# A change to a kernel

A Trainium2 kernel in raw Bass. Each change is traced through the code before it is run; then its result is given, and at the end why.

## The inputs

From the reference program:

~~~python
D_MODEL = 1024
BATCH = 1
SEQ = 256
DEPTH = 2
MEM_LEN = 256
GRID_W = 64
CHUNK = 128
Q_BLOCK = 128
EPS = 1e-6
GM_GROUPS = 4
GM_GROUP_DIM = 128
GM_WIDTH = GM_GROUPS * GM_GROUP_DIM
HEAD_DIM = 64
N_Q_HEADS = 8
N_KV_HEADS = 2
Q_PER_KV = N_Q_HEADS // N_KV_HEADS
ATT_WIDTH = N_Q_HEADS * HEAD_DIM
KV_WIDTH = N_KV_HEADS * HEAD_DIM
ROPE_THETA = 10000.0
MIX_WIDTH = GM_WIDTH + ATT_WIDTH
IN_WIDTH = 2 * GM_WIDTH + ATT_WIDTH + 2 * KV_WIDTH
SPLITS = (GM_WIDTH, 2 * GM_WIDTH, 2 * GM_WIDTH + ATT_WIDTH, 2 * GM_WIDTH + ATT_WIDTH + KV_WIDTH)
X_HEADS = 4
X_HEAD_DIM = D_MODEL // X_HEADS
N_EXPERTS = 16
EC_FACTOR = 2
EXPERT_FF = 1024
RWKV_HEADS = 8
RWKV_HEAD_DIM = 64
RWKV_DIM = RWKV_HEADS * RWKV_HEAD_DIM
DECAY_LORA = 64
ICLR_LORA = 64
GATE_LORA = 128
LNX_EPS = 64e-5
MLA_HEADS = 8
QK_NOPE_DIM = 64
QK_ROPE_DIM = 32
V_HEAD_DIM = 64
Q_LORA_RANK = 256
KV_LORA_RANK = 128
NEG_INF = -1e30
FFN_DIM = 2816
CONV_WIDTH = 3
NORM_EPS = 1e-6
MAX_POS_OFFSET = 1024
def setup_inputs(seed=0):
    out = dict(first_inputs(seed))
    for name, value in second_inputs(seed + 1).items():
        if name != "x":
            out[name + "_2"] = value
    return out
def setup_inputs(seed=0):
    import zlib
    import numpy as np
    out = dict(_drawn_inputs(seed))
    spreads = {}
    factors = {'xattn_norm_g': 4.088,
     'attn_norm_2': 2.767,
     'iclr_base_2': 2.971,
     'lnx_w_2': 6.483,
     'lnx_b_2': 6.608,
     'q_norm_2': 8.0,
     'kv_norm_2': 7.12,
     'conv_b_2': 3.676,
     'final_norm_2': 7.883,
     'ffn_norm_2': 2.969}
    for name, (base, spread) in spreads.items():
        noise = np.random.default_rng([zlib.crc32(name.encode()), seed]).standard_normal(out[name].shape)
        drawn = base * np.exp(spread * noise) if base else spread * noise
        out[name] = jnp.asarray(drawn.astype(out[name].dtype))
    for name, factor in factors.items():
        out[name] = (out[name] * factor).astype(out[name].dtype)
    return out
~~~

## The kernel

This version passes the check below. Parts that the changes do not touch are left out, as marked.

~~~python
import math
import numpy as np
import concourse.bass as bass
from concourse import mybir
from concourse.alu_op_type import AluOpType as ALU
F32 = mybir.dt.float32
F32R = mybir.dt.float32r
I32 = mybir.dt.int32
U32 = mybir.dt.uint32
ACT = mybir.ActivationFunctionType
AX = mybir.AxisListType
P = 128
D = 1024
KD = D // P
T = 256
NT = T // P
L = 2
EPS = 1e-6
BANK = 512
GM_W, GM_G = 512, 4
NQ, NKV, HD = 8, 2, 64
# ... lines 22 to 24 left out
RW = 512
PAIRS = RW // P
# ... lines 27 to 29 left out
SHIFT_TILES = 14
QL, KVL, PE_D, NOPE = 256, 128, 32, 64
MH = 8
QKD = NOPE + PE_D
LAT = QL + KVL + PE_D
FFN = 2816
NF = FFN // P
NUP = NF // 2
LNX_EPS = 64e-5
SLOTS = 6
SLAB = 4096
class Slab:
    def __init__(self, slot, landed, held):
        self.slot, self.landed, self.held = slot, landed, held
def ring_plan(slabs):
    landed, held = [0] * SLOTS, [0] * SLOTS
    plan = []
    for s, n in slabs:
        landed[s] += 16 * n
        plan.append(Slab(s, landed[s], held[s]))
# ... lines 50 to 53 left out
H_IN, H_OUT, H_XQ, H_XO, HALVES1 = 0, 7, 11, 15, 19
LANDED1_LAYER = [n + 16 * E for n in LANDED1]
HELD1_LAYER = [n + E for n in HELD1]
SG_SLOT = SLOTS - 1
NDN = -(-NF // 4)
# ... lines 59 to 64 stand in the diff
    at = 0
    for name, width in (("ident", P), ("head_sum", P), ("ones", P), ("cos1", NT * HD // 2), ("sin1", NT * HD // 2),
                        ("iota_row", T), ("iota_col", NT), ("expert_diag", E), ("causal", P),
                        ("low16", P), ("up16", P), ("low32x", P), ("up32", P), ("up32d", P),
                        ("scan", T), ("freq", PE_D // 2), ("eps", 64), ("neg_half", 1), ("kk_eps", 1),
# ... lines 70 to 77 left out
        at, width = CONST_COLS[name]
# ... lines 79 to 108 left out
def _layout(items):
    cols, at = {}, 0
    for name, width in items:
        cols[name] = (at, width)
# ... lines 113 to 121 left out
for late, cols in ((LATE1, PAR1), (LATE2, PAR2)):
    cols.update((name, (SOON + at, width)) for name, (at, width) in late.items())
NPAR = SOON + max(NLATE1, NLATE2)
def columns(v):
# ... lines 126 to 154 left out
def group(name, pre=(), first=(), mid=(), second=(), post=()):
    GROUPS[name] = (pre, first, mid, second, post)
group("inputs", pre=[("inputs_loaded", 80)])
group("soon", pre=[("soon0_loaded", 16)], first=[("soon1_loaded", 16)], second=[("soon2_loaded", 16)])
group("soon_set", first=[("par1_set", 1)], second=[("par2_set", 1)])
group("late", first=[("late1_loaded", 16)], second=[("late2_loaded", 16)])
group("fin", mid=[("fin1_loaded", 16)], post=[("fin2_loaded", 16)])
group("store", post=[("out_stored", 32)])
group("norm_sq", pre=[("m_sq", 2)], first=[("h1_sq", 2), ("v_sq", 2), ("br_sq", 4), ("h2_sq", 2), ("h3_sq", 2)],
      mid=[("f1_sq", 2)], second=[("n1_sq", 2), ("l_sq", 4), ("n2_sq", 2)], post=[("f2_sq", 2)])
group("norm_rstd", pre=[("m_rstd", 1)],
      first=[("h1_rstd", 1), ("v_rstd", 1), ("qk_rstd", 1), ("br_rstd", 1), ("h2_rstd", 1), ("h3_rstd", 1)],
      mid=[("f1_rstd", 1)], second=[("n1_rstd", 1), ("l_rstd", 1), ("n2_rstd", 1)],
      post=[("f2_rstd", 1)])
group("norm_mean", pre=[("m_mean", 1)],
      first=[("h1_mean", 1), ("v_mean", 1), ("qk_mean", 1), ("br_mean", 1), ("h2_mean", 1), ("h3_mean", 1)],
      mid=[("f1_mean", 1)], second=[("n1_mean", 1), ("l_mean", 1), ("n2_mean", 1)],
      post=[("f2_mean", 1)])
group("norm_xn", pre=[("m_xn", 2)], first=[("h1_xn", 2), ("v_norm", 2), ("br_xn", 4), ("h2_xn", 2), ("h3_xn", 2)],
      second=[("n1_xn", 2), ("l_norm", 4), ("n2_xn", 2)])
# ... lines 175 to 183 stand in the diff
group("gqa_pe_scores", first=[("sc_full", 2)], second=[("s2_full", 2)])
group("gqa_pe_turn", first=[("pT_full", 8)], second=[("p2_T", 6)])
group("gqa_pe_out", first=[("at_full", 2)], second=[("o2_full", 2)])
group("gqa_act_exp", first=[("sc_exp", 2 * NQ)], second=[("s2_exp", 2 * MH)])
group("gqa_act_cols", first=[("pT_a", 4)], second=[("p2_cols_a", 3)])
group("gqa_dve_max", first=[("sc_max", 2)], second=[("s2_max", 2)])
group("gqa_dve_cols", first=[("pT_d", 4)], second=[("p2_cols_d", 3)])
group("mla_dve_rows", second=[("p2_rows", 2)])
group("gqa_dve_out", first=[("at_rows", 2)], second=[("o2_cols", 2)])
group("res_pe", first=[("out1_full", 4), ("out2_full", 4)], second=[("out3_full", 4), ("down_full", 4)])
group("res_dve", pre=[("x_start", 1)], first=[("x_mixed", 4), ("x_attended", 4), ("x_routed", 4)],
      mid=[("x_first", 2)], second=[("h_mixed", 4), ("h_ffn", 4)], post=[("y_final", 2)])
# ... lines 196 to 205 left out
    group(n, first=[(n, E)])
# ... lines 207 to 209 left out
for n, c in (("rw_full", 7), ("kk_full", 2), ("lat_full", 2), ("lora_full", 4), ("kk_root", 2), ("kk_sq", 1), ("lat_rows", 2)):
    group(n, second=[(n, c)])
group("rw_act", second=[("rw_scaled", 14), ("lora_in", 1), ("lora_sig", 8), ("decays", 3)])
group("rw_dve", second=[("mu_set", 1), ("rw_cols", 14), ("log_w", 1), ("log_c", 4), ("c_less", 1)])
for n, c in (("pair_in", 5), ("tok_T", 2), ("tok_d", 2), ("tok_a", 1), ("prod_full", 3), ("prod_masked", 7), ("inv_full", 11),
             ("inv_a", 4), ("inv_d", 7), ("u_full", 1), ("u_rows", 1), ("wu_full", 1), ("wu_rows", 1), ("gh_full", 1),
             ("gh_set", 4), ("q_full", 1), ("q_set", 1), ("state_full", NCH - 2), ("state_set", NCH - 2), ("y_full", 1),
             ("y_cols", 1), ("gates_full", 2), ("gates_sig", 2)):
    group(n, second=[(n, c * PAIRS)])
group("gn_pe", second=[("gn_full", 2), ("bonus_full", 2), ("gateup_full", 2), ("var_full", 2)])
group("gn_act", second=[("gateup_in", 1), ("gn_sq", 2), ("gn_root", 2)])
# ... lines 221 to 228 stand in the diff
group("ffn_gelu", second=[("up_gelu", NUP)])
group("ffn_conv", second=[("up_conv", NUP)])
group("ffn_act", second=[("up_act", NUP)])
class Signals:
    def __init__(self, nc, ctx):
        self.of = {}
        for name, phases in GROUPS.items():
            sem = ctx.enter_context(nc.semaphore(name))
            base = 0
            for i, phase in enumerate(phases):
                per, at = sum(n for _, n in phase), 0
                for signal, n in phase:
                    assert signal not in self.of, signal
                    self.of[signal] = (sem, base, per, at, n)
                    at += n
                base += per * (L if i in (1, 3) else 1)
    def __call__(self, signal):
        return self.of[signal][0]
    def at(self, signal, l, k=None):
        sem, base, per, at, n = self.of[signal]
        k = n if k is None else k
        return sem, l * per + (base + at) + k
    def prev(self, signal, l):
        sem, base, per, at, n = self.of[signal]
        assert at + n == per and base > 0
        return sem, l * per + base
# ... lines 255 to 257 left out
def allocate(nc, ctx):
# ... lines 259 to 262 left out
    m.ring = sb("ring", SLOTS, SLAB)
    m.x = sb("x", NT, D)
    m.xn = sb("xn", NT, D)
    hT_at = -(-nc.sbuf_base // 32) * 32
    m.hT = sb("hT", KD, T)
# ... lines 268 to 271 left out
    m.stat = sb("stat", 256)
    m.cs2 = sb("cs2", 2, NT, PE_D // 2)
    area_at = -(-nc.sbuf_base // 32) * 32
# ... lines 275 to 277 left out
    m.ps = ctx.enter_context(nc.psum_tensor("ps", [P, 8, BANK], F32))
# ... lines 279 to 281 left out
    m.at, m.prev = m.s.at, m.s.prev
    def const(name):
        at, width = CONST_COLS[name]
# ... lines 285 to 288 left out
        at, width = cols[name]
        return m.par[:, at:at + width]
    m.par1 = lambda name: par(PAR1, name)
    m.par2 = lambda name: par(PAR2, name)
# ... lines 293 to 305 left out
    base = used[0]
# ... lines 307 to 326 left out
    m.R, m.K, m.V = view(PAIRS, T, at=0), view(PAIRS, T), view(PAIRS, T)
    m.wa, m.gg = view(T), view(T)
    m.lat = view(NT, LAT)
    after_lat = used[0]
# ... lines 331 to 337 left out
    m.H = flat[:, 1024:2048].rearrange("p (n b) -> p n b", b=P)
# ... lines 339 to 341 left out
    m.G, m.S = view(NCH, P), view(NCH - 2, P)
# ... lines 343 to 347 left out
    m.pm = view(MH, T, at=after_lat)
    m.qmT, m.kmT = view(MH, T), view(MH, T)
    m.pe_tmp = view(4, NT * (MH + 1) * PE_D // 2, at=after_lat + 5 * PAIRS * T)
    m.pmT = m.xn[:, :, :].rearrange("p t (h k b) -> p (t h) k b", k=2, b=P)
    m.o2T = m.K
    m.sg = m.ring[:, SG_SLOT].rearrange("p (t n) -> p t n", t=NT)
    m.m1 = view(2, BANK, at=after_lat)
    m.rope_tmp = view(4, NT * PE_D // 2, at=0)
    m.cb = view(2, 2, T, at=2 * NF * T)
    def over(name, base, at, *shape):
        return nc.alloc_sbuf_tensor_at(name, [P, *shape], F32R, offset=base + 4 * at)
    m.act_hi, m.act_lo = over("act_hi", area_at, 0, NF, T), over("act_lo", area_at, NF * T, NF, T)
# ... lines 360 to 365 stand in the diff
    m.fin2 = m.hT[:, 0:4, :].rearrange("p k n -> p (k n)")
    return m
def slab(m, slot, k, n):
    return m.ring[:, slot, 0:k * n].rearrange("p (k n) -> p k n", n=n)
def high(m, hi, lo, whole):
    return m.nc.scalar.activation(hi, whole, ACT.Copy)
def low(m, hi, lo, whole):
    return m.nc.vector.tensor_tensor(lo, whole, hi, ALU.subtract)
def act_high_columns(m, act, dst, gain, full, base, done, banks=range(4)):
    for b in banks:
        act.wait_ge(full, base + b + 1)
# ... lines 377 to 387 stand in the diff
        ins = m.nc.tensor.matmul(out, lhs[a], rhs[b], start=start and i == 0, stop=stop and i == 2)
        if i == 0:
            first = ins
    return first, ins
def act_squares(m, act, src, junk, sums, scale, done):
    for s, j, c in zip(src, junk, sums):
        m.nc.scalar.activation(j, s, ACT.Square, scale=scale, accum_out=c).then_inc(done, 1)
# ... lines 395 to 401 left out
def act_columns(m, act, dst, gain, full, base, done):
    for b in (0, 1):
        act.wait_ge(full, base + b + 1)
        for k in (2 * b, 2 * b + 1):
            m.nc.scalar.activation(dst[:, k, :], m.ps[:, b, (k % 2) * T:(k % 2 + 1) * T], ACT.Copy,
                                   scale=gain[:, k:k + 1]).then_inc(done, 1)
def dve_columns(m, dve, dst, gain, full, base, done):
    for b in (2, 3):
        dve.wait_ge(full, base + b + 1)
        for k in (2 * b, 2 * b + 1):
            m.nc.vector.tensor_scalar(dst[:, k, :], m.ps[:, b, (k % 2) * T:(k % 2 + 1) * T], gain[:, k:k + 1], None,
                                      ALU.mult).then_inc(done, 1)
def dve_scale_rows(m, dst, src, rstd, done):
    for t in range(NT):
        m.nc.vector.tensor_scalar(dst[:, t, :], src[:, t, :], rstd[:, t:t + 1], None, ALU.mult).then_inc(done, 1)
def pe_rows(m, pe, out, lhs, w, ks, k0, start, stop):
    ins = None
# ... lines 419 to 424 left out
    ins = None
    for i, k in enumerate(ks):
        ins = m.nc.tensor.matmul(out, w[:, k, c:c + P], rhs[:, k, :], start=i == 0, stop=i == len(ks) - 1)
    return ins
def sync_start(m, sp):
    done = m.s("inputs_loaded")
    sp.dma_start(m.con[:, :], m.d["consts"]).then_inc(done, 16)
    sp.dma_start(m.mem_g[:, :], m.d["fix"][:, 0:KD]).then_inc(done, 16)
    sp.dma_start(m.pos_i[:, :], m.d["positions"]).then_inc(done, 16)
    sp.dma_start(m.mem_rows, m.d["mem"].rearrange("b (t p) d -> p (b t) d", p=P)).then_inc(done, 16)
    sp.dma_start(m.x[:, :, :], m.d["x"].rearrange("b (t p) d -> p (b t) d", p=P)).then_inc(done, 16)
# ... lines 436 to 442 left out
def gpsimd_rstd(m, pool, l, name, squares, c, width, eps):
    at = CONST_COLS["eps"][0] + eps
    out = m.stat[:, 64 + c:64 + c + width]
    pool.wait_ge(*m.at(squares, l))
    m.nc.gpsimd.tensor_tensor(out, m.stat[:, c:c + width], m.con[:, at:at + width], ALU.add).then_inc(m.s(name + "_mean"), 1)
# ... lines 448 to 452 left out
def vector_start(m, dve):
# ... lines 454 to 456 left out
    m.nc.vector.memset(m.stat[:, 255:256], 0.0).then_inc(m.s("x_start"), 1)
# ... lines 458 to 460 left out
def ring_wait(m, eng, slot, held):
    eng.wait_ge(m.free[slot], held + 1)
def sync_first(m, sp, l):
    d = m.d
    def load(i, dst, src):
        g = PLAN1[i]
        ring_wait(m, sp, g.slot, l * HELD1_LAYER[g.slot] + g.held)
        sp.dma_start(dst, src).then_inc(m.landed[g.slot], 16)
# ... lines 469 to 472 left out
    def half(i, w, nh, kh):
# ... lines 474 to 492 left out
def landed1(m, pe, l, i):
    g = PLAN1[i]
    pe.wait_ge(m.landed[g.slot], l * LANDED1_LAYER[g.slot] + g.landed)
def half1(m, q):
    first, i = ((W_IN1, q // 2) if q < H_OUT else (W_OUT1, q - H_OUT) if q < H_XQ else
                (W_XQ, (q - H_XQ) // 2) if q < H_XO else (W_XO, q - H_XO))
    slot, size = PLAN1[first + i].slot, SLAB // 2
    buffer = (q - max(h for h in (H_IN, H_OUT, H_XQ, H_XO) if h <= q)) % 2
    if first == W_XQ:
        cut = lambda a: a[:, slot, :].rearrange("p (k n) -> p k n", k=KD)[:, :, buffer * T:(buffer + 1) * T]
        return first + i, m.hi[:, buffer].rearrange("p (k n) -> p k n", k=KD), cut(m.ring_lo), cut(m.ring)
    at = buffer * size if first == W_IN1 else 0
    return first + i, m.hi[:, buffer], m.ring_lo[:, slot, at:at + size], m.ring[:, slot, at:at + size]
def tensor_first(m, pe, l):
    nc, ps, at = m.nc, m.ps, m.at
    mm = nc.tensor.matmul
    def weights(i, k=KD, n=BANK):
        landed1(m, pe, l, i)
        return slab(m, PLAN1[i].slot, k, n)
    def used(i):
        return m.free[PLAN1[i].slot]
    def parts(q, n):
        pe.wait_ge(*at("w1_lo", l, q + 1))
        hi, lo = half1(m, q)[1:3]
        return [a if len(a.shape) == 3 else a.rearrange("p (k n) -> p k n", n=n) for a in (hi, lo)]
# ... lines 518 to 522 left out
    def into_residual(first, q0, cols, half_cols, full):
        for j in range(4):
            nh, kh = j // 2, j % 2
            if j < 2:
                pe.wait_ge(*at(cols, l, half_cols * (j + 1)))
# ... lines 528 to 539 left out
    columns = (m.hT_hi1, m.hT_lo)
    release = []
    def free_released(ins):
        ins.then_inc(used(release.pop()), 1)
# ... lines 544 to 686 left out
def tensor_experts(m, pe, l, release, free_released, columns_of):
    nc, ps, at = m.nc, m.ps, m.at
    mm = nc.tensor.matmul
# ... lines 690 to 699 left out
        ins = nc.tensor.transpose(ps[0:E, 6, t * P:(t + 1) * P], m.aff[:, t, :], m.ident)
# ... lines 701 to 704 left out
        ins = nc.tensor.transpose(ps[:, 6, i * E:(i + 1) * E], m.rep[0:E, i].rearrange("p g c -> p (g c)"), m.ident[0:E, 0:E])
# ... lines 706 to 713 left out
    with pe.Fori(0, E) as e:
# ... lines 715 to 737 left out
        for nh in range(2):
            slab_landed(4 + nh)
            for k in range(KD):
                c, half = k % 4, k // 4
# ... lines 742 to 764 left out
def scalar_first(m, act, l):
    nc, ps, at, s = m.nc, m.ps, m.at, m.s
# ... lines 767 to 771 left out
    def split(q, *buffer_used):
# ... lines 773 to 776 left out
        high(m, *half).then_inc(s("w1_hi"), 1)
# ... lines 778 to 847 left out
    for b in range(4):
        act.wait_ge(*at("xo_full", l, b + 1))
        go(m.hT_hi1[:, 2 * b:2 * b + 2, :], two(ps[:, b, :]), ACT.Copy).then_inc(s("xo_cols_a"), 1)
# ... lines 851 to 867 left out
    at, s = m.at, m.s
# ... lines 869 to 878 left out
def add_into_x(m, dve, full, base, done, halves=(0, 1)):
    for i in range(2 * halves[0], 2 * halves[-1] + 2):
        nh, t = i // 2, i % 2
        dve.wait_ge(full, base + i + 1)
        xs = m.x[:, t, nh * BANK:(nh + 1) * BANK]
        m.nc.vector.tensor_tensor(xs, xs, m.ps[:, 4 + i, :], ALU.add).then_inc(done, 1)
def bc(ap, n):
    return ap.unsqueeze(len(ap.shape)).to_broadcast([*ap.shape, n])
def vector_norm(m, dve, l, name, gain):
    dve.wait_ge(*m.at(name + "_rstd", l))
    dve_scale_rows(m, m.xn, m.x, m.stat[:, 64:66], m.s(name + "_xn"))
    dve_columns(m, dve, m.hT, gain, *m.at(name + "_T", l, 0), m.s(name + "_cols_d"))
def vector_parts(m, dve, l):
    def split(q):
        dve.wait_ge(*m.at("w1_hi", l, q + 1))
        low(m, *half1(m, q)[1:]).then_inc(m.s("w1_lo"), 1)
    def high_norm(name, gain, q):
        dve.wait_ge(*m.at(name + "_rstd", l))
# ... lines 897 to 903 stand in the diff
    vector_mix(m, dve, l)
    vector_memory(m, dve, l)
    vector_route(m, dve, l)
    vector_experts(m, dve, l)
def vector_set_par(m, dve, l, loaded, done):
    dve.wait_ge(*m.prev(loaded, l))
    m.nc.vector.tensor_copy(m.par[:, 0:SOON], m.soon[:, :]).then_inc(m.s(done), 1)
    dve.wait_ge(*m.at(done, l))
def vector_mix(m, dve, l):
    v, ps, at, s = m.nc.vector, m.ps, m.at, m.s
    vector_set_par(m, dve, l, "soon1_loaded", "par1_set")
    split, high_norm = vector_parts(m, dve, l)
    high_norm("h1", m.par1("mix_g"), H_IN)
# ... lines 917 to 920 left out
    for t in range(NT):
        v.scalar_tensor_tensor(m.vg[:, t, :], m.vg[:, t, :], m.stat[:, 68 + t:69 + t], m.par1("v_g"), ALU.mult, ALU.mult)\
# ... lines 923 to 935 left out
    v.tensor_reduce(ss, m.rot, axis=AX.X, op=ALU.add).then_inc(s("qk_ss"), 1)
# ... lines 937 to 940 left out
    for h0, h1, g in ((0, NQ, 0), (NQ, HEADS_QK, 1)):
        gain = m.par1("qk_g")[:, g * HD:(g + 1) * HD].unsqueeze(1).unsqueeze(1).to_broadcast([P, NT, h1 - h0, HD])
# ... lines 943 to 960 left out
        ins = v.tensor_copy(m.kd[:, t], m.rot[:, t, NQ:, :].unsqueeze(2).to_broadcast([P, NKV, 2, HD]))
# ... lines 962 to 964 left out
    for t in range(NT):
        dve.wait_ge(*at("mix_full", l, t + 1))
        for g in range(GM_G):
            part = slice(g * P, (g + 1) * P)
            v.scalar_tensor_tensor(m.merged[:, t, part], ps[:, 4 + t, part], m.par1("b_s")[:, g:g + 1], m.ug[:, t, part],
                                   ALU.add, ALU.mult).then_inc(s("gm_rows"), 1)
    for t in range(NT):
        dve.wait_ge(*at("sc_full", l, t + 1))
        mx = m.stat[:, S_MAX + NQ * t:S_MAX + NQ * (t + 1)]
# ... lines 974 to 976 left out
    for t in range(NT):
# ... lines 978 to 983 left out
        inv = m.stat[:, S_INV + NQ * t:S_INV + NQ * (t + 1)]
        dve.wait_ge(*at("sc_exp", l, NQ * (t + 1)))
        v.reciprocal(inv, m.stat[:, S_SUM + NQ * t:S_SUM + NQ * (t + 1)])
# ... lines 987 to 991 left out
    for t in range(NT):
        for br in range(2):
            part = slice(br * GM_W, (br + 1) * GM_W)
            c = 70 + 2 * t + br
# ... lines 996 to 1002 stand in the diff
def vector_memory(m, dve, l):
    v, ps, at, s = m.nc.vector, m.ps, m.at, m.s
    split, high_norm = vector_parts(m, dve, l)
    high_norm("h2", m.par1("x_g"), H_XQ)
    for q in range(H_XQ + 2, H_XO + 2):
        split(q)
    for t in range(NT):
        dve.wait_ge(*at("xs_full", l, t + 1))
        mx = m.stat[:, S_XMAX + XH * t:S_XMAX + XH * (t + 1)]
# ... lines 1012 to 1014 left out
    for t in range(NT):
        dve.wait_ge(*at("xs_exp", l, XH * (t + 1)))
        inv = m.stat[:, S_XINV + XH * t:S_XINV + XH * (t + 1)]
        v.reciprocal(inv, m.stat[:, S_XSUM + XH * t:S_XSUM + XH * (t + 1)])
# ... lines 1019 to 1023 left out
    for b in range(4):
        dve.wait_ge(*at("xo_cols_a", l, b + 1))
        two_k = slice(2 * b, 2 * b + 2)
        v.tensor_tensor(m.hT_lo[:, two_k, :], two(ps[:, b, :]), m.hT_hi1[:, two_k, :], ALU.subtract).then_inc(s("xo_cols_d"), 1)
    for half in range(2):
# ... lines 1029 to 1031 left out
    v, ps, at, s = m.nc.vector, m.ps, m.at, m.s
# ... lines 1033 to 1067 left out
    v, ps, at, s = m.nc.vector, m.ps, m.at, m.s
# ... lines 1069 to 1072 left out
        v.tensor_tensor(m.tokT, ps[:, 0, 0:KD * CAP].rearrange("p (k c) -> p k c", c=CAP), bc(m.par1("ffn_g"), CAP), ALU.mult)\
# ... lines 1074 to 1096 left out
def sync_second(m, sp, l):
    d = m.d
    after_first = [L * n for n in HELD1_LAYER]
    def free(i):
        g = PLAN2[i]
        ring_wait(m, sp, g.slot, l * HELD2[g.slot] + (after_first[g.slot] + g.held))
    def load(i, dst, src):
        sp.dma_start(dst, src).then_inc(m.landed[PLAN2[i].slot], 16)
    def layer(name):
        return d[name][bass.ds(l, 1)].rearrange("l (k p) n -> p (l k) n", p=P)
    def whole(i, name, c0, k=KD, n=BANK, k0=0):
# ... lines 1108 to 1113 left out
    keys, kv_up, q_up = lat_slab(m)
# ... lines 1115 to 1141 left out
def landed2(m, eng, l, i):
    g = PLAN2[i]
    eng.wait_ge(m.landed[g.slot], l * LANDED2[g.slot] + (L * LANDED1_LAYER[g.slot] + g.landed))
def tensor_second(m, pe, l):
    nc, ps, at, s = m.nc, m.ps, m.at, m.s
    mm = nc.tensor.matmul
    release = []
    def landed(i):
        landed2(m, pe, l, i)
    def weights(i, k=KD, n=BANK):
        landed(i)
        return slab(m, PLAN2[i].slot, k, n)
    def used(i):
        return m.free[PLAN2[i].slot]
    def free_released(ins):
        if release:
            ins.then_inc(used(release.pop()), 1)
    def tile_products(out, w, c, rhs, ks):
        for i, k in enumerate(ks):
            ins = mm(out, w[:, k, c:c + P], rhs[:, k, :], start=i == 0, stop=i == len(ks) - 1)
            if i == 0:
                free_released(ins)
        return ins
    def norm_columns(name):
        pe.wait_ge(*at(name + "_xn", l))
        pe_columns(m, m.xn, s(name + "_T"))
# ... lines 1168 to 1183 stand in the diff
                    .then_inc(s("kk_full"), 1)
# ... lines 1185 to 1199 stand in the diff
            pe.wait_ge(*at("kk_root", l))
            pe.wait_ge(*at("lora_in", l))
            pe.wait_ge(*at("rw_cols", l, 13))
            up = m.par2("lora_up")
            for b in range(4):
                rows = slice(64 * (b // 2), 64 * (b // 2) + 64)
                for i in range(2):
                    tile = 2 * (b % 2) + i
                    ins = mm(half_bank(m, (5, 6, 7, 0)[b], i), up[rows, tile * P:(tile + 1) * P], m.wa[rows, :],
                             start=True, stop=True)
                ins.then_inc(s("lora_full"), 1)
    with pe.Fori(0, PAIRS) as p:
        tensor_pair(m, pe, l, p, landed)
    release += [W_GATES + j for j in range(4)]
    tensor_rwkv_out(m, pe, l, free_released)
    tensor_mla(m, pe, l, used)
    pe.wait_ge(*at("o2_cols", l))
    for j, src in ((0, m.yaT), (1, m.o2T)):
        w = weights((W_ORW, W_OMLA)[j], 4, D)
# ... lines 1219 to 1241 left out
    columns = (m.hT_hi, m.hT_lo)
    for j in range(NUP):
        if j >= 4:
            pe.wait_ge(*at("up_act", l, j - 3))
        for g in range(2):
            q = 2 * j + g
            pe.wait_ge(*at("w_lo", l, q + 1))
            w = [a.rearrange("p (k n) -> p k n", k=KD) for a in ffn_half(m, q)[:2]]
            for c in range(2):
                for k in range(KD):
                    first, ins = exact(m, half_bank(m, (2 * j + g) % 8, c), [a[:, k, c * P:(c + 1) * P] for a in w],
                                       [a[:, k, :] for a in columns], k == 0, k == KD - 1)
                    free_released(first)
            ins.then_inc(s("up_full"), 1)
        release.append(W_UP + j)
    pe.wait_ge(*at("up_act", l))
    for r in range(NF // 2):
        q = 2 * NUP + r
        pe.wait_ge(*at("w_lo", l, q + 1))
        w = [a.rearrange("p (k n) -> p k n", k=2) for a in ffn_half(m, q)[:2]]
        for b in range(4):
            nh, t = b // 2, b % 2
            for i in range(2):
                k = 2 * r + i
                first, ins = exact(m, ps[:, 4 + b, :], [a[:, k, t * P:(t + 1) * P] for a in (m.act_hi, m.act_lo)],
                                   [a[:, i, nh * BANK:(nh + 1) * BANK] for a in w], k == 0, k == NF - 1)
                free_released(first)
            if r == NF // 2 - 1:
                ins.then_inc(s("down_full"), 1)
        if r < NF // 2 - 1:
            ins.then_inc(s("dn_half"), 1)
# ... lines 1273 to 1278 stand in the diff
    slot = PLAN2[i].slot
    return m.hi[:, q % 2, :], m.ring_lo[:, slot, half], m.ring[:, slot, half]
def half_bank(m, b, i):
    return m.ps[:, b, i * T:(i + 1) * T]
def tensor_pair(m, pe, l, p, landed):
    nc, ps, s = m.nc, m.ps, m.s
    mm = nc.tensor.matmul
# ... lines 1286 to 1295 left out
    def fill(n):
        for _ in range(n):
            t, k = next(gates)
            ins = mm(ps[:, 6 + t, :], m.hT[:, k, t * P:(t + 1) * P],
                     m.ring[:, bass.ds(p, 1), k * BANK:(k + 1) * BANK].rearrange("p o n -> p (o n)"),
# ... lines 1301 to 1341 left out
        ins = mm(ps[:, 4, (2 * h + t) * HD:(2 * h + t + 1) * HD], M["Aak"][:, h, t, :], m.kvtok[:, 1, t, h * HD:(h + 1) * HD],
                 start=True, stop=True)
# ... lines 1344 to 1360 left out
        ins = mm(unit(5, h, t), M["D"][:, h, t, :], m.rb[:, h, t, :], start=True, stop=True)
# ... lines 1362 to 1364 left out
        ins = mm(ps[h * HD:(h + 1) * HD, 4, t * P:(t + 1) * P], m.WU[:, t, 0, h, :], M["Arb"][:, h, t, :], start=True, stop=True)
# ... lines 1366 to 1385 left out
    for c in range(1, NCH):
# ... lines 1387 to 1389 left out
        if c < NCH - 1:
            mm(ps[:, 0, (c % 4) * P:(c % 4 + 1) * P], m.G[:, c, :], state, start=True, stop=True).then_inc(s("state_full"), 1)
        t, r = c // CT, slice((c % CT) * CH, (c % CT + 1) * CH)
        ins = mm(ps[:, 4 + t, r], state, m.QT[:, t, r], start=False, stop=True, skip_group_check=True)
# ... lines 1394 to 1403 left out
    ps, at, s = m.ps, m.at, m.s
    mm = m.nc.tensor.matmul
# ... lines 1406 to 1433 left out
def tensor_mla(m, pe, l, used):
    nc, ps, at, s = m.nc, m.ps, m.at, m.s
    mm = nc.tensor.matmul
    _, kv_up, q_up = lat_slab(m)
    pe.wait_ge(*at("l_cols", l))
    for i in range(8):
# ... lines 1440 to 1444 left out
        if i < 4:
            c0, c1 = (0, BANK)[i % 2], (BANK, MH * QKD)[i % 2]
# ... lines 1447 to 1449 left out
        else:
            c0 = (i % 2) * BANK
            mm(out, m.latT[:, 2, t * P:(t + 1) * P], kv_up[:, 0, c0:c0 + BANK], start=True, stop=True).then_inc(s("kv2_full"), 1)
# ... lines 1453 to 1473 left out
    done = 0
    for t in range(NT):
        pe.wait_ge(*at("p2_rows", l, t + 1))
        banks = (2, 3) if t == 0 else (4, 5, 6, 7)
# ... lines 1478 to 1500 left out
def shift_tile(m, i):
    return (m.R, m.K, m.V)[i // 4][:, i % 4, :] if i < 12 else (m.wa, m.gg)[i - 12]
S_MU = 208
def scalar_second(m, act, l):
# ... lines 1505 to 1516 stand in the diff
        if i == 11:
            for b in range(2):
                act.wait_ge(*at("kk_full", l, b + 1))
                go(m.rs[:, 2 * b:2 * b + 2, :], two(ps[:, 6 + b, :]), ACT.Sqrt, bias=m.const("kk_eps")).then_inc(s("kk_root"), 1)
# ... lines 1521 to 1524 left out
    for b in range(4):
        act.wait_ge(*at("lora_full", l, b + 1))
        for i in range(2):
            tile = 2 * (b % 2) + i
            go((m.LW, m.A)[b // 2][:, tile, :], half_bank(m, (5, 6, 7, 0)[b], i), ACT.Sigmoid,
               bias=m.par2(("decay_base", "iclr_base")[b // 2])[:, tile:tile + 1]).then_inc(s("lora_sig"), 1)
# ... lines 1531 to 1537 left out
    for t in range(NT):
        for i, part in enumerate((slice(0, QL), slice(QL, QL + KVL))):
            n = part.stop - part.start
            go(junk[:, t * (QL + KVL) + part.start:t * (QL + KVL) + part.stop], m.lat[:, t, part], ACT.Square,
# ... lines 1542 to 1544 left out
    for c in range(3):
        if c != 1:
            act.wait_ge(*at("l_T", l, c // 2 + 1))
        gain = m.par2("q_g")[:, c:c + 1] if c < 2 else m.par2("kv_g")
        go(m.latT[:, c, :], half_bank(m, 2 + c // 2, c % 2), ACT.Copy, scale=gain).then_inc(s("l_cols"), 1)
# ... lines 1550 to 1555 left out
    for i in range(4):
        t, c0, c1 = i // 2, (0, BANK)[i % 2], (BANK, MH * QKD)[i % 2]
        act.wait_ge(*at("q2_full", l, i + 1))
        go(m.qm[:, t].rearrange("p h d -> p (h d)")[:, c0:c1], ps[:, 2 + i % 2, 0:c1 - c0], ACT.Copy).then_inc(s("q2_rows"), 1)
    for i in range(4):
        act.wait_ge(*at("kv2_full", l, i + 1))
        heads = ps[:, 2 + i % 2, :].rearrange("p (h d) -> p h d", d=2 * NOPE)
        half = slice(4 * (i % 2), 4 * (i % 2) + 4)
        go(m.km[:, i // 2, half, 0:NOPE], heads[:, :, 0:NOPE], ACT.Copy).then_inc(s("kv2_rows"), 1)
# ... lines 1565 to 1581 left out
    for b in (0, 1):
        act.wait_ge(*at("merged_T", l, b + 1))
        go(m.hT[:, 2 * b:2 * b + 2, :], two(ps[:, b, :]), ACT.Copy).then_inc(s("merged_cols_a"), 1)
    norm_squares(m, act, at("h_mixed", l), s("n2_sq"))
    act_high_columns(m, act, m.hT_hi, m.par2("ffn_g"), *at("n2_T", l, 0), s("n2_cols_a"))
    def split(q):
        if q < 2 * NUP + NF // 2:
# ... lines 1589 to 1594 left out
            high(m, *ffn_half(m, q)).then_inc(s("w_hi"), 1)
    split(0)
    split(1)
    for j in range(NUP):
# ... lines 1599 to 1602 left out
        for c in range(2):
            f = 2 * j + c
            go(m.cb[:, j % 2, c, :], half_bank(m, 2 * j % 8, c), ACT.Identity, bias=m.par2("conv_b")[:, f:f + 1],
               scale=m.par2("conv_w")[:, 2 * NF + f:2 * NF + f + 1]).then_inc(s("up_base"), 1)
# ... lines 1607 to 1615 left out
def scalar_pair(m, act, l, p):
    ps, s, M = m.ps, m.s, m.mat
    count = pair_counter(m, l, p)
    def copy(wait, dst, src, done):
        act.wait_ge(*count(*wait))
        return m.nc.scalar.activation(dst, src, ACT.Copy).then_inc(s(done), 1)
# ... lines 1622 to 1631 left out
        ins = m.nc.scalar.activation(m.WU[:, :, :, h, :], units(5)[:, h].rearrange("p t (w b) -> p t w b", w=2), ACT.Copy)
# ... lines 1633 to 1637 left out
    at, s = m.at, m.s
# ... lines 1639 to 1645 left out
def vector_rope(m, dve):
# ... lines 1647 to 1656 left out
    for step in (magic, -magic):
        dve.drain()
        v.tensor_scalar(turns, turns, step, None, ALU.add)
    c1 = 6.28125
    c2 = float(np.float32(round((2 * math.pi - c1) * 2 ** 20) / 2 ** 20))
    for part in (c1, c2, 2 * math.pi - c1 - c2):
        dve.drain()
        v.scalar_tensor_tensor(sin, turns, -part, sin, ALU.mult, ALU.add)
# ... lines 1665 to 1672 left out
    v.tensor_scalar(cos, cos, -1.0, math.pi / 2, ALU.mult, ALU.add).then_inc(m.s("rope_ang"), 1)
def tiles_bc(par):
    return bc(par, T)
def vector_second(m, dve, l):
    v, ps, at, s = m.nc.vector, m.ps, m.at, m.s
# ... lines 1678 to 1685 stand in the diff
            ALU.mult, ALU.add).then_inc(s("rw_cols"), 1)
        if i == 7:
            dve.wait_ge(*at("rw_cols", l, 8))
            v.tensor_tensor(m.KK, m.K, tiles_bc(m.par2("k_k")), ALU.mult)
            dve.drain()
            v.tensor_tensor(m.sq, m.KK, m.KK, ALU.mult).then_inc(s("kk_sq"), 1)
    dve.wait_ge(*at("kk_root", l))
    v.reciprocal(m.rs, m.rs)
# ... lines 1694 to 1701 stand in the diff
    v.tensor_scalar(m.LW, m.LW, -math.exp(-0.5), None, ALU.mult).then_inc(s("log_w"), 1)
    dve.wait_ge(*at("log_w", l))
    for i in range(PAIRS):
        v.tensor_tensor_scan(m.C[:, i, :], m.const("scan"), m.LW[:, i, :], 0.0, ALU.mult, ALU.add).then_inc(s("log_c"), 1)
    dve.wait_ge(*at("log_c", l))
    v.tensor_tensor(m.LW, m.C, m.LW, ALU.subtract).then_inc(s("c_less"), 1)
    dve.wait_ge(*at("lora_sig", l))
    stt(m.sq, m.A, 1.0, tiles_bc(m.par2("k_a")), ALU.subtract, ALU.mult)
    dve.drain()
# ... lines 1711 to 1716 stand in the diff
    v.memset(m.stat[:, 254:255], 0.0)
    with dve.Fori(0, PAIRS) as p:
        vector_pair(m, dve, l, p)
    vector_rwkv_out(m, dve, l)
    vector_mla(m, dve, l)
    dve.wait_ge(*at("gates_sig", l))
    for i in range(4):
# ... lines 1724 to 1728 left out
        v.tensor_tensor(m.xn[:, t, nh * BANK:(nh + 1) * BANK], m.m1[:, 0, :], m.m1[:, 1, :], ALU.add).then_inc(s("merged"), 1)
        dve.drain()
    for b in (2, 3):
        dve.wait_ge(*at("merged_T", l, b + 1))
        v.tensor_copy(m.hT[:, 2 * b:2 * b + 2, :], two(ps[:, b, :])).then_inc(s("merged_cols_d"), 1)
# ... lines 1734 to 1740 stand in the diff
            low(m, *ffn_half(m, q)).then_inc(s("w_lo"), 1)
    split(0)
    split(1)
    for j in range(NUP):
        split(2 * j + 2)
        dve.wait_ge(*at("up_base", l, 2 * j + 2))
        for back in (1, 2):
            for c in range(2):
                f = (2 - back) * NF + 2 * j + c
                dst = m.cb[:, j % 2, c, back:]
                ins = stt(dst, half_bank(m, 2 * j % 8, c)[:, 0:T - back], m.par2("conv_w")[:, f:f + 1], dst, ALU.mult, ALU.add)
# ... lines 1752 to 1767 left out
def vector_pair(m, dve, l, p):
    v, ps, s, M = m.nc.vector, m.ps, m.s, m.mat
# ... lines 1770 to 1797 left out
    tt(M["ID"].rearrange("p h t b -> p (h t) b"), M["D"].rearrange("p h t b -> p (h t) b"),
       m.ident.unsqueeze(1).to_broadcast([P, 2 * NT, P]), ALU.add).then_inc(s("prod_masked"), 1)
# ... lines 1800 to 1808 left out
    tt(M["ID"], units(2), M["ID"], ALU.add).then_inc(s("inv_d"), 1)
    wait("inv_full", 6)
    tt(M["D2"].rearrange("p h t b -> p (h t) b"), ps[:, 3, :].rearrange("p (u b) -> p u b", b=P),
       m.ident.unsqueeze(1).to_broadcast([P, 2 * NT, P]), ALU.add).then_inc(s("inv_d"), 1)
    wait("inv_d", 4)
    wait("inv_full", 7)
    tt(M["D2T"], units(0), M["D2"], ALU.add).then_inc(s("inv_d"), 1)
# ... lines 1816 to 1819 left out
    tt(M["D"], units(0), M["D"], ALU.add).then_inc(s("inv_d"), 1)
    wait("q_full", 1)
    tt(m.QT, ps[:, 4, 0:T].rearrange("p (t b) -> p t b", t=NT), m.arp[:, :, 1, :], ALU.add).then_inc(s("q_set"), 1)
# ... lines 1823 to 1841 left out
def vector_rwkv_out(m, dve, l):
    v, ps, at, s = m.nc.vector, m.ps, m.at, m.s
    tt = v.tensor_tensor
    def banks(b):
        return ps[:, b:b + 2, :].rearrange("p b (a n) -> p (b a) n", n=T)
    dve.wait_ge(*at("l_rstd", l))
    for t in range(NT):
        for i, part in enumerate((slice(0, QL), slice(QL, QL + KVL))):
            c = 74 + 2 * t + i
            v.tensor_scalar(m.lat[:, t, part], m.lat[:, t, part], m.stat[:, c:c + 1], None, ALU.mult).then_inc(s("l_norm"), 1)
    for b in range(2):
        dve.wait_ge(*at("gn_full", l, b + 1))
        yb = m.y[:, 2 * b:2 * b + 2, :]
        v.scalar_tensor_tensor(yb, two(ps[:, b, :]), -1.0 / HD, yb, ALU.mult, ALU.add).then_inc(s("y_mid"), 1)
    tt(m.A, m.R, m.K, ALU.mult)
    dve.drain()
    tt(m.A, m.A, tiles_bc(m.par2("r_k")), ALU.mult).then_inc(s("bonus_in"), 1)
# ... lines 1859 to 1874 left out
    v, ps, at, s = m.nc.vector, m.ps, m.at, m.s
# ... lines 1876 to 1929 left out
def sync_end(m, sp, out):
    for t in range(NT):
        sp.wait_ge(*m.at("y_final", 0, t + 1))
        sp.dma_start(out[0, t * P:(t + 1) * P, :], m.xn[:, t, :]).then_inc(m.s("out_stored"), 16)
# ... lines 1934 to 1999 left out
~~~

## The check

Each version is built for the chip and then run in the instruction-level simulator with its race detector on. The run must end, and the outputs must be finite and agree with the reference within bounds. A version can fail by a data race, a semaphore race, a deadlock, NaN or inf, wrong values, a read of memory that it has not written, or a refusal by the build. The simulator fills memory that was never written with NaN and refuses most reads of bytes that still belong to an earlier tile.

## Change 1, to the kernel above

~~~diff
--- before.py
+++ after.py
@@ -59,6 +59,7 @@
 PLAN2, LANDED2, HELD2 = ring_plan(
     [(s, 1) for s in (0, 1, 2, 3)] + [(4, 3)] + [(s, 1) for s in (0, 1, 2, 3, 0, 1, 2, 3)] +
     [((4 + i) % SLOTS, 2) for i in range(NUP)] + [((4 + NUP + i) % SLOTS, 1) for i in range(NDN)])
+HALVES2 = 8
 W_IN2, W_LAT, W_GATES, W_ORW, W_OMLA, W_OUT2, W_UP, W_DN = 0, 4, 5, 9, 10, 11, 13, 13 + NUP
 CONST_COLS = {}
 def _const_layout():
@@ -175,9 +176,9 @@
 group("norm_T", pre=[("m_T", 4)], first=[("h1_T", 4), ("br_T", 4), ("h2_T", 4), ("h3_T", 4)],
       second=[("n1_T", 4), ("l_T", 2), ("n2_T", 4)])
 group("norm_cols_a", pre=[("m_cols_a", 4)], first=[("h1_cols_a", KD), ("br_cols_a", KD), ("h2_cols_a", KD), ("h3_cols_a", 4)],
-      second=[("n1_cols_a", 4), ("l_cols", 3), ("n2_cols_a", KD)])
+      second=[("n1_cols_a", KD), ("n1_hT_a", 4), ("l_cols", 3), ("n2_cols_a", KD)])
 group("norm_cols_d", pre=[("m_cols_d", 4)], first=[("h1_cols_d", KD), ("br_cols_d", KD), ("h2_cols_d", KD), ("h3_cols_d", 4)],
-      second=[("n1_cols_d", 4), ("n2_cols_d", KD)])
+      second=[("n1_cols_d", KD), ("n1_hT_d", 4), ("n2_cols_d", KD)])
 group("mix_pe", first=[("uv_full", 4), ("qkv_full", 4), ("mix_full", 2), ("qk_T", 3)])
 group("mix_act", first=[("uv_gelu", 4), ("q_cols", 2)])
 group("mix_dve", first=[("qkv_rows", 4), ("qk_ss", 1), ("qk_rot", 1), ("k_cols", 1), ("gm_rows", 2 * GM_G)])
@@ -221,8 +222,8 @@
 group("gn_dve", second=[("y_mid", 2), ("bonus_in", 1), ("ya_cols", 2)])
 group("mla_pe", second=[("q2_full", 4), ("kv2_full", 4), ("qk2_T", 8), ("br2_full", 8), ("merged_T", 4), ("up_full", 2 * NUP), ("dn_half", NF // 2 - 1)])
 group("half_pe", first=[("half_used", 5)])
-group("parts_hi", first=[("w1_hi", HALVES1)], second=[("w_hi", 2 * NUP + NF // 2)])
-group("parts_lo", first=[("w1_lo", HALVES1)], second=[("w_lo", 2 * NUP + NF // 2)])
+group("parts_hi", first=[("w1_hi", HALVES1)], second=[("w2_hi", HALVES2), ("w_hi", 2 * NUP + NF // 2)])
+group("parts_lo", first=[("w1_lo", HALVES1)], second=[("w2_lo", HALVES2), ("w_lo", 2 * NUP + NF // 2)])
 group("mla_act", second=[("q2_rows", 4), ("kv2_rows", 8), ("qk2_cols_a", 4), ("merged_cols_a", 2)])
 group("mla_dve", second=[("qk2_rot", 1), ("qk2_cols_d", 4), ("merged", 4), ("merged_cols_d", 2)])
 group("ffn_base", second=[("up_base", 2 * NUP)])
@@ -360,6 +361,8 @@
     m.hi = over("slab_hi", area_at, 12288, 2, SLAB // 2)
     m.hT_hi1 = over("hT_hi1", area_at, 10240, KD, T)
     m.hT_hi = over("hT_hi", area_at, 16384, KD, T)
+    m.n1_hi = over("n1_hi", area_at, after_lat + 5 * PAIRS * T, KD, T)
+    m.n1_lo = over("n1_lo", area_at, 16384, KD, T)
     m.hT_lo = over("hT_lo", hT_at, 0, KD, T)
     m.ring_lo = over("ring_lo", ring_at, 0, SLOTS, SLAB)
     m.fin1 = view(D, at=12288)
@@ -377,11 +380,11 @@
         for k in (2 * b, 2 * b + 1):
             m.nc.scalar.activation(dst[:, k, :], m.ps[:, b, (k % 2) * T:(k % 2 + 1) * T], ACT.Copy,
                                    scale=gain[:, k:k + 1]).then_inc(done, 1)
-def dve_low_columns(m, dve, hi, gain, high_done, base, done, banks=range(4)):
+def dve_low_columns(m, dve, lo, hi, gain, high_done, base, done, banks=range(4)):
     for b in banks:
         dve.wait_ge(high_done, base + 2 * b + 2)
         for k in (2 * b, 2 * b + 1):
-            m.nc.vector.scalar_tensor_tensor(m.hT_lo[:, k, :], m.ps[:, b, (k % 2) * T:(k % 2 + 1) * T], gain[:, k:k + 1],
+            m.nc.vector.scalar_tensor_tensor(lo[:, k, :], m.ps[:, b, (k % 2) * T:(k % 2 + 1) * T], gain[:, k:k + 1],
                                              hi[:, k, :], ALU.mult, ALU.subtract).then_inc(done, 1)
 def exact(m, out, lhs, rhs, start, stop):
     for i, (a, b) in enumerate(((0, 0), (0, 1), (1, 0))):
@@ -897,7 +900,7 @@
         dve_scale_rows(m, m.xn, m.x, m.stat[:, 64:66], m.s(name + "_xn"))
         for half in range(2):
             split(q + half)
-            dve_low_columns(m, dve, m.hT_hi1, gain, *m.at(name + "_cols_a", l, 0), m.s(name + "_cols_d"),
+            dve_low_columns(m, dve, m.hT_lo, m.hT_hi1, gain, *m.at(name + "_cols_a", l, 0), m.s(name + "_cols_d"),
                             (2 * half, 2 * half + 1))
     return split, high_norm
 def vector_first(m, dve, l):
@@ -996,7 +999,7 @@
             v.tensor_scalar(m.xn[:, t, part], m.merged[:, t, part], m.stat[:, c:c + 1], None, ALU.mult).then_inc(s("br_xn"), 1)
     for half in range(2):
         split(H_OUT + half)
-        dve_low_columns(m, dve, m.hT_hi1, m.par1("branch_g"), *at("br_cols_a", l, 0), s("br_cols_d"), (2 * half, 2 * half + 1))
+        dve_low_columns(m, dve, m.hT_lo, m.hT_hi1, m.par1("branch_g"), *at("br_cols_a", l, 0), s("br_cols_d"), (2 * half, 2 * half + 1))
     for half in range(2):
         split(H_OUT + 2 + half)
         add_into_x(m, dve, *at("out1_full", l, 0), s("x_mixed"), (half,))
@@ -1168,16 +1171,24 @@
         pe.wait_ge(*at(name + "_cols_a", l))
         pe.wait_ge(*at(name + "_cols_d", l))
     norm_columns("n1")
-    for j in range(4):
-        w = weights(W_IN2 + j)
-        for c in range(4 if j < 3 else 2):
-            i = 4 * j + c
-            ins = tile_products(half_bank(m, (4, 5, 6, 7, 0, 1, 2)[i // 2], i % 2), w, c * P, m.hT, range(KD))
-            if i % 2:
-                ins.then_inc(s("rw_full"), 1)
-        if j < 3:
-            release.append(W_IN2 + j)
-        if j == 2:
+    columns = (m.n1_hi, m.n1_lo)
+    def parts(q):
+        pe.wait_ge(*at("w2_lo", l, q + 1))
+        return half2(m, q)[0:2]
+    for q in range(SHIFT_TILES // 2):
+        if q == 4:
+            pe.wait_ge(*at("n1_hT_a", l))
+            pe.wait_ge(*at("n1_hT_d", l))
+        w = parts(q)
+        for c in range(2):
+            for k in range(KD):
+                first, ins = exact(m, half_bank(m, (4, 5, 6, 7, 0, 1, 2)[q], c), [a[:, k, c * P:(c + 1) * P] for a in w],
+                                   [a[:, k, :] for a in columns], k == 0, k == KD - 1)
+                free_released(first)
+        ins.then_inc(s("rw_full"), 1)
+        if q % 2:
+            release.append(W_IN2 + q // 2)
+        if q == 5:
             pe.wait_ge(*at("kk_sq", l))
             for b in range(2):
                 mm(ps[:, 6 + b, :], m.const("head_sum"), m.sq[:, 2 * b:2 * b + 2, :], start=True, stop=True)\
@@ -1185,15 +1196,19 @@
     keys = lat_slab(m)[0]
     landed(W_LAT)
     pe.wait_ge(*at("rw_cols", l, 2))
-    for t in range(NT):
-        for cols, w_part, c0 in ((slice(0, QL), w, QL), (slice(QL, LAT), keys, 0)):
-            for k in range(KD):
-                ins = mm(ps[:, 3 + t, cols], m.hT[:, k, t * P:(t + 1) * P], w_part[:, k, c0:c0 + cols.stop - cols.start],
-                         start=k == 0, stop=k == KD - 1)
-                if k == 0:
-                    if t == NT - 1 and c0 == 0:
-                        release.append(W_IN2 + 3)
-                    free_released(ins)
+    w = parts(HALVES2 - 1)
+    for t in range(NT):
+        tokens = slice(t * P, (t + 1) * P)
+        for k in range(KD):
+            first, ins = exact(m, ps[:, 3 + t, 0:QL], [a[:, k, tokens] for a in columns], [a[:, k, :] for a in w],
+                               k == 0, k == KD - 1)
+            free_released(first)
+        if t == NT - 1:
+            release.append(W_IN2 + 3)
+        for k in range(KD):
+            ins = mm(ps[:, 3 + t, QL:LAT], m.hT[:, k, tokens], keys[:, k, :], start=k == 0, stop=k == KD - 1)
+            if k == 0:
+                free_released(ins)
         ins.then_inc(s("lat_full"), 1)
         if t == 0:
             pe.wait_ge(*at("late2_loaded", l))
@@ -1273,6 +1288,10 @@
             if r % 2:
                 release.append(W_DN + r // 2)
     mm(ps[:, 0, 0:32], m.ident, m.ident[:, 0:32], start=True, stop=True).then_inc(used(W_DN + NDN - 1), 1)
+def half2(m, q):
+    slot, half = PLAN2[W_IN2 + q // 2].slot, slice(q % 2 * T, (q % 2 + 1) * T)
+    cut = lambda a: a[:, slot, :].rearrange("p (k n) -> p k n", k=KD)[:, :, half]
+    return m.hi[:, q % 2].rearrange("p (k n) -> p k n", k=KD), cut(m.ring_lo), cut(m.ring)
 def ffn_half(m, q):
     i = W_UP + q // 2
     half = slice(q % 2 * (SLAB // 2), (q % 2 + 1) * (SLAB // 2))
@@ -1505,12 +1524,22 @@
     nc, ps, at, s = m.nc, m.ps, m.at, m.s
     go = nc.scalar.activation
     col = lambda c: m.stat[:, c:c + 1]
+    def split_in(q):
+        landed2(m, act, l, W_IN2 + q // 2)
+        if q >= 2:
+            act.wait_ge(*at("rw_full", l, q - 1))
+        high(m, *half2(m, q)).then_inc(s("w2_hi"), 1)
     norm_squares(m, act, m.prev("h_ffn", l), s("n1_sq"))
+    split_in(0)
+    split_in(1)
     act.wait_ge(*at("par2_set", l))
-    act_columns(m, act, m.hT, m.par2("attn_g"), *at("n1_T", l, 0), s("n1_cols_a"))
+    act_high_columns(m, act, m.n1_hi, m.par2("attn_g"), *at("n1_T", l, 0), s("n1_cols_a"))
+    act_columns(m, act, m.hT, m.par2("attn_g"), *at("n1_T", l, 0), s("n1_hT_a"))
     act.wait_ge(*at("mu_set", l))
     for i in range(SHIFT_TILES):
         if i % 2 == 0:
+            if i // 2 + 2 < HALVES2:
+                split_in(i // 2 + 2)
             act.wait_ge(*at("rw_full", l, i // 2 + 1))
         go(shift_tile(m, i), half_bank(m, (4, 5, 6, 7, 0, 1, 2)[i // 2], i % 2), ACT.Copy, scale=col(S_MU + i))\
             .then_inc(s("rw_scaled"), 1)
@@ -1678,8 +1707,18 @@
     stt = v.scalar_tensor_tensor
     vector_set_par(m, dve, l, "soon2_loaded", "par2_set")
     v.tensor_scalar(m.stat[:, S_MU:S_MU + SHIFT_TILES], m.par2("mu"), -1.0, 1.0, ALU.mult, ALU.add).then_inc(s("mu_set"), 1)
-    vector_norm(m, dve, l, "n1", m.par2("attn_g"))
+    def split_in(q):
+        dve.wait_ge(*at("w2_hi", l, q + 1))
+        low(m, *half2(m, q)).then_inc(s("w2_lo"), 1)
+    dve.wait_ge(*at("n1_rstd", l))
+    dve_scale_rows(m, m.xn, m.x, m.stat[:, 64:66], s("n1_xn"))
+    split_in(0)
+    dve_low_columns(m, dve, m.n1_lo, m.n1_hi, m.par2("attn_g"), *at("n1_cols_a", l, 0), s("n1_cols_d"))
+    split_in(1)
+    dve_columns(m, dve, m.hT, m.par2("attn_g"), *at("n1_T", l, 0), s("n1_hT_d"))
     for i in range(SHIFT_TILES):
+        if i % 2 == 0 and i // 2 + 2 < HALVES2:
+            split_in(i // 2 + 2)
         dve.wait_ge(*at("rw_scaled", l, i // 2 * 2 + 2))
         dst = shift_tile(m, i)
         stt(dst[:, 1:], half_bank(m, (4, 5, 6, 7, 0, 1, 2)[i // 2], i % 2)[:, 0:T - 1], m.par2("mu")[:, i:i + 1], dst[:, 1:],
@@ -1694,8 +1733,7 @@
     dve.drain()
     v.tensor_tensor(m.KK, m.KK, m.rs, ALU.mult)
     dve.drain()
-    for zero in (m.G, m.H):
-        v.memset(zero, 0.0)
+    v.memset(m.H, 0.0)
     dve.wait_ge(*at("lat_full", l, 1))
     v.tensor_copy(m.lat[:, 0, :], ps[:, 3, 0:LAT]).then_inc(s("lat_rows"), 1)
     dve.wait_ge(*at("lora_sig", l, 4))
@@ -1711,6 +1749,7 @@
     stt(m.K, m.sq, 1.0, m.K, ALU.add, ALU.mult)
     v.tensor_tensor(m.A, m.KK, m.A, ALU.mult)
     dve.wait_ge(*at("lat_full", l, 2))
+    v.memset(m.G, 0.0)
     v.tensor_copy(m.lat[:, 1, :], ps[:, 4, 0:LAT]).then_inc(s("lat_rows"), 1)
     dve.drain()
     dve.wait_ge(*at("decays", l))
@@ -1734,7 +1773,7 @@
     add_into_x(m, dve, *at("out3_full", l, 0), s("h_mixed"))
     dve.wait_ge(*at("n2_rstd", l))
     dve_scale_rows(m, m.xn, m.x, m.stat[:, 64:66], s("n2_xn"))
-    dve_low_columns(m, dve, m.hT_hi, m.par2("ffn_g"), *at("n2_cols_a", l, 0), s("n2_cols_d"))
+    dve_low_columns(m, dve, m.hT_lo, m.hT_hi, m.par2("ffn_g"), *at("n2_cols_a", l, 0), s("n2_cols_d"))
     def split(q):
         if q < 2 * NUP + NF // 2:
             dve.wait_ge(*at("w_hi", l, q + 1))
~~~

### Trace

1. The diff, hunk by hunk.
- `HALVES2 = 8`: a new count.
- `n1_cols_a` and `n1_cols_d` grow to 8, and `n1_hT_a` and `n1_hT_d` (4 each) follow them in the same semaphores.
- `w2_hi` and `w2_lo` (8 each) go before `w_hi` and `w_lo`.
- `n1_hi` sits at `after_lat + 5*PAIRS*T` and `n1_lo` at 16384, both `KD x T`.
- `dve_low_columns` takes `lo` as an argument; three calls are altered.
- `tensor_second`: seven halves of exact products into banks 4,5,6,7,0,1,2, then `lat` in banks 3 and 4.
- `half2`: buffer `q % 2` of `m.hi`, plus a column half of ring slots 0 to 3.
- `scalar_second` and `vector_second`: `split_in`, high and low columns, and a second pass that writes `hT`.
- `memset(m.G)` moves behind `lat_full` 2.

2. Signal order. ACT increments `norm_cols_a` with 8 highs, 4 `hT` columns, `l_cols`, then `n2`; this is the order of the group. DVE does 8 lows, 4 `hT`, then `n2`. `w2_*` precede `w_*` on both engines. `n2_cols_*` and `w_*` stay last in their phases, so the assertion in `prev` would still hold for them. The counts agree.

3. Shapes. A slab is 8 x 512 and `half2` cuts 8 x 256. Halves 0 to 6 carry tiles 0 to 13. Half 7 is columns 256:512 of slab 3, which the old code took as `c0 = QL`, width 256. `exact` starts at `k == 0, i == 0` and stops at `k == 7, i == 2`, and the halves of a bank run one after the other. The lat shape is `ps[:, 3+t, 0:256]` from 128-token columns. All is legal for TensorE.

4. Ring releases. q=1 appends slab 0, and the first matmul of q=2 increments its semaphore. q=3 is paid at q=4 and q=5 at q=6. Slab 3 is appended after the exact products of t=1 and paid by the first `keys` matmul. The Trainium skill's tensor page says matmuls complete in program order, so each release follows the last read of its slab. That is one release per slab, as before.

5. Can `m.hi` be overwritten early? `split_in(2)` waits `rw_full` 1 (half 0 done), `split_in(3)` waits 2, and `split_in(7)` waits 6 (half 5 done). DVE's own read of the buffer is covered because PE waits `w2_lo` before it multiplies. Halves 0 and 1 have no such wait, but `norm_squares` takes `m.prev("h_ffn", l)`. That stands behind `down_full` in layer 1 and behind `x_first` in layer 0. The FFN reads and, presumably, the `fin1` bytes at 12288 are finished by then; the line that reads `fin1` is left out.

6. Deadlock? ACT at i=0 waits `rw_full` 1, which needs `w2_lo` 1, and that DVE gives before its low columns. At q=4 PE waits `n1_hT_a` and `n1_hT_d`, both issued before the shift loops. After q=5 PE waits `kk_sq`, which DVE gives after tile 7; that needs `rw_scaled` 8, hence `rw_full` 4, and `w2_hi` up to 6, hence `rw_full` 4 again. Half 6 is split at i=8 behind `rw_full` 5, half 7 at i=10 behind `rw_full` 6. No cycle.

7. Area overlap. `R,K,V` take 3072 words, `wa,gg` 512 and `lat` 832, so `after_lat` is 4416 and `n1_hi` covers 9536 to 11584. `m.hi` covers 12288 to 16384 and `n1_lo` 16384 to 18432, where `hT_hi` already fits. In layer 1 the old contents under `n1_hi` and `n1_lo` are `act_lo`, `cb` and `hT_hi`, whose consumers precede `h_ffn`. Do `rs`, `LW`, `A`, `C` or the `decays` outputs lie above 9536, written while `lat` still reads `n1_hi`? Lines 331 to 337 are left out, so nothing is concluded. The move of the `G` zeroing behind `lat_full` 2 fits a layout where `G` overlaps `n1_lo`.

8. PSUM against TensorE. Half 4 writes bank 0, where `hT` columns are read; the waits at `q == 4` order that, and cover banks 1, 2 and 3 as well. Bank 4 for lat t=1 waits `rw_cols` 2. `kk_full` in banks 6 and 7 waits `kk_sq`, after tiles 4 to 7. `hT`, which `keys` and the gates read, is complete at the same wait. Ordered.

9. PSUM between ACT and DVE. ACT runs `act_high_columns` over banks 0,1,2,3, then `act_columns(m, act, m.hT, ..., s("n1_hT_a"))`, which reads banks 0 and 1 again. DVE runs `split_in(0)`, then `dve_low_columns` over banks 0 to 3, where bank b waits only `n1_cols_a` >= 2b+2.
For bank 0 DVE may start at value 2. ACT's second read of bank 0 starts after its eighth high column and waits only `n1_T`, long satisfied. Does anything make it wait for DVE's low columns of banks 0 and 1? ACT has no wait on `n1_cols_d` or `w2_lo` there; its next waits are `mu_set` and later `rw_full`. None orders the pair.

10. Can they overlap in time? DVE first subtracts 2048 elements per partition, about 2 us by the VectorE page's one element per cycle at 0.96 GHz. It then makes four low columns of 256 from banks 0 and 1. ACT makes eight high columns, roughly 0.3 us or more each, and then returns to bank 0. The two spans lie near each other, and DVE at bank 1 may easily meet ACT at bank 0 or 1.

11. Does read against read matter? The Trainium skill's PSUM page counts ScalarE-read with VectorE-read on the same bank and quadrant as a collision that raises an error and mostly returns wrong data. The kernel elsewhere keeps the two apart: the old n1 pass gave ACT banks 0 and 1 and DVE banks 2 and 3, and the shift tiles wait for both tiles of a bank (`i // 2 * 2 + 2`). In the opposite direction there is no trouble: DVE's `hT` reads of banks 2 and 3 come after its last low column, hence after `n1_cols_a` 8, while ACT is in banks 0 and 1.

12. The moved `memset(m.G)` stands before the second `lat` copy and a `dve.drain()`, ahead of the pair loop, so `G` is zero before use.

13. Weighing. Arithmetic, counts, ring and deadlock all close. What stays open is the unordered pair of step 9: `act_columns` into `hT` from banks 0 and 1 against `dve_low_columns` on the same banks. It involves reads only, so whether it shows depends on the check treating a bank conflict between readers as a race, and perhaps on timing. The hidden layout lines leave a smaller second chance of a race. The forecast is a PSUM bank conflict, with a pass as the main alternative.

Verdict before the run: it fails with a data race (chance of passing: 42 in 100).

### Result

The version failed with a data race.

~~~text
PsumBankConflict: PSUM bank conflict (core 0): Activation READ(ps) and the earlier DVE READ(ps) both use PSUM bank 0, partitions 0-31, and nothing orders them: the earlier instruction is DVE instruction #465 and engine Activation is only synchronized with DVE instructions through #462.
Prior Instruction I-2265 : DVE TensorScalarPtr out=[dt.float32r@n1_lo_55_set+256:[[2048, 128], [1, 256]]] in=[dt.float32@ps_set+256:[[4096, 128], [1, 256]], dt.float32@par_set+1:[[1316, 128], [1, 1]], dt.float32r@n1_hi_54_set+256:[[2048, 128], [1, 256]]] op0=AluOpType.mult reverse0=False op1=AluOpType.subtract reverse1=False apply_transpose=False is_tensor_scalar_addr=False is_scalar_tensor_tensor=True is_tensor_tensor_scan=False negate_second_output=False  update:S[norm_cols_d]++1
Current Instruction I-1096 : ACT Activation wait:S[norm_T]>=R[Activation_tmp_1075] out=[dt.float32@hT_set:[[2048, 128], [1, 256]]] in=[dt.float32@ps_set:[[4096, 128], [1, 256]], 0, dt.float32@par_set:[[1316, 128], [1, 1]], 0] func=ActivationFunctionType.Copy  update:S[norm_cols_a]++1
~~~

## Trying a fix

Step 9 found it: `act_columns` reads bank 0 (I-1096, into `hT`) while `dve_low_columns` (I-2265, into `n1_lo+256`, k=1) also reads it. Activation is synchronized with DVE only through #462, short of #465. ACT must wait for four `n1_cols_d` counts, covering banks 0 and 1.

~~~diff
--- before.py
+++ after.py
@@ -1535,4 +1535,5 @@
     act.wait_ge(*at("par2_set", l))
     act_high_columns(m, act, m.n1_hi, m.par2("attn_g"), *at("n1_T", l, 0), s("n1_cols_a"))
+    act.wait_ge(*at("n1_cols_d", l, 4))
     act_columns(m, act, m.hT, m.par2("attn_g"), *at("n1_T", l, 0), s("n1_hT_a"))
     act.wait_ge(*at("mu_set", l))
~~~

Count 4 follows DVE's last low column of bank 1, so both banks pass to ACT in order. No cycle arises: DVE needs only `w2_hi` 1 and `n1_cols_a` 4, both given before the new wait. All increments of `norm_cols_d` printed here are DVE's, in order. The remaining risk is a hidden second race: outputs of `decays`, in left-out lines, may overlap `n1_hi` while the second `lat` tile reads it. Chance of passing: 77 in 100.

The patched version passed the check.

The pass confirms that the wait orders ACT's second pass and closes no cycle; the patched version was not run on a chip. It cures the fault. It gives up ACT rereading bank 0 during DVE's bank 1 lows: two counts would do for bank 0. The forecast's "DVE needs only `w2_hi` 1 and `n1_cols_a` 4" is false: DVE also waits for `soon2_loaded`, `par2_set` and `n1_rstd`. These stand before its `n1_xn` counts, on which the transposes that ACT awaits depend, so they close no cycle. Its `decays` worry guessed at left-out lines.

## Why change 1 failed

The deciding rule stands in the message and in the Trainium skill's page "PSUM — Partial Sum Buffer": two engines must not access one bank and quadrant at the same time, reads included and whatever the columns, and the check asks that something order them. Before the change each bank of the n1 pass had one reader.

On a chip, the page gives `PSUM_COLLISION` and mostly wrong data for colliding readers if the two overlap in time; nothing prevents that overlap. Not run there.

The trace in hindsight. The forecast was right, by the right cause. The deciding steps 9 and 11 hold.

Step 5 rested partly on the unprinted `fin1` read, and step 7 left the overlap of `n1_hi` with unprinted views open. The patched version keeps `n1_hi`, `n1_lo` and the `split_in` waits in place, so its pass settles those doubts for the simulator. Step 13's doubt, whether readers count, is settled by the message.

To carry over. When a change adds a second pass by one engine over PSUM banks that another engine also reads, look for an order between the two accesses to each shared bank and quadrant, by a wait or a chain of waits, even though both only read and touch different columns.
